# A change to a kernel

A Trainium2 kernel in raw Bass. Each change is traced through the code before it is run; then its result is given, and at the end why.

## The inputs

From the reference program:

~~~python
D_MODEL = 1024
BATCH = 1
SEQ = 256
DEPTH = 1
CHUNK = 64
Q_BLOCK = 128
RWKV_WIDTH = D_MODEL // 2
RWKV_HEAD = 64
RWKV_HEADS = RWKV_WIDTH // RWKV_HEAD
DECAY_LORA = 64
AAA_LORA = 64
GATE_LORA = 128
DIFF_WIDTH = D_MODEL - RWKV_WIDTH
DIFF_HEAD = 64
DIFF_HEADS = DIFF_WIDTH // (2 * DIFF_HEAD)
MEM_LEN = 256
XATTN_HEADS = 4
XATTN_HEAD = D_MODEL // XATTN_HEADS
N_EXPERTS = 32
TOP_K = 4
D_FF = D_MODEL
SWIGLU_LIMIT = 7.0
SWIGLU_ALPHA = 1.702
MOE_BLOCK = 256
NORM_EPS = 1e-5
GN_EPS = 64e-5
RWKV_COL_SIZES = (RWKV_WIDTH, RWKV_WIDTH, RWKV_WIDTH, DECAY_LORA, AAA_LORA, GATE_LORA)
SHIFT_COLS = sum(RWKV_COL_SIZES)
IN_COLS = SHIFT_COLS + 3 * DIFF_WIDTH
kernel_name = "hybrid_rwkv7_diffattn_moe_block"
_drawn_inputs = setup_inputs
def setup_inputs(seed: int = 0) -> dict:
    key = jax.random.key(seed)
    ks = iter(jax.random.split(key, 40))
    L, D, E, F = DEPTH, D_MODEL, N_EXPERTS, D_FF
    nrm = lambda shape, s: jax.random.normal(next(ks), shape, jnp.float32) * s
    ratio = jnp.linspace(0.0, 1.0, RWKV_WIDTH, dtype=jnp.float32)
    return {
        "x": nrm((BATCH, SEQ, D), 1.0),
        "mem": nrm((BATCH, MEM_LEN, D), 1.0),
        "norm1_g": 1.0 + nrm((L, D), 0.02),
        "w_in": nrm((L, D, IN_COLS), D ** -0.5),
        "mu_shift": jax.random.uniform(next(ks), (L, SHIFT_COLS), jnp.float32),
        "w0": (-6.5 + 5.0 * ratio ** 0.9)[None, :] + nrm((L, RWKV_WIDTH), 0.1),
        "w2": nrm((L, DECAY_LORA, RWKV_WIDTH), 0.1 * DECAY_LORA ** -0.5),
        "a0": nrm((L, RWKV_WIDTH), 0.1),
        "a2": nrm((L, AAA_LORA, RWKV_WIDTH), AAA_LORA ** -0.5),
        "g2": nrm((L, GATE_LORA, RWKV_WIDTH), GATE_LORA ** -0.5),
        "k_k": 0.85 + nrm((L, RWKV_WIDTH), 0.02),
        "k_a": 1.0 + nrm((L, RWKV_WIDTH), 0.02),
        "r_k": nrm((L, RWKV_HEADS, RWKV_HEAD), 0.1),
        "lnx_g": 1.0 + nrm((L, RWKV_WIDTH), 0.02),
        "lnx_b": nrm((L, RWKV_WIDTH), 0.02),
        "lam_q1": nrm((L, DIFF_HEAD), 0.1),
        "lam_k1": nrm((L, DIFF_HEAD), 0.1),
        "lam_q2": nrm((L, DIFF_HEAD), 0.1),
        "lam_k2": nrm((L, DIFF_HEAD), 0.1),
        "subln_g": 1.0 + nrm((L, 2 * DIFF_HEAD), 0.02),
        "w_out": nrm((L, D, D), D ** -0.5),
        "norm2_g": 1.0 + nrm((L, D), 0.02),
        "mem_norm_g": 1.0 + nrm((L, D), 0.02),
        "wq_x": nrm((L, D, D), D ** -0.5),
        "wkv_x": nrm((L, D, 2 * D), D ** -0.5),
        "wo_x": nrm((L, D, D), D ** -0.5),
        "norm3_g": 1.0 + nrm((L, D), 0.02),
        "router_w": nrm((L, D, E), D ** -0.5),
        "router_b": nrm((L, E), 0.01),
        "moe_w1": nrm((L, E, D, 2 * F), D ** -0.5),
        "moe_b1": nrm((L, E, 2 * F), 0.01),
        "moe_w2": nrm((L, E, F, D), F ** -0.5),
        "moe_b2": nrm((L, E, D), 0.01),
        "final_g": 1.0 + nrm((D,), 0.02),
    }
def setup_inputs(seed=0):
    import zlib
    import numpy as np
    out = dict(_drawn_inputs(seed))
    spreads = {}
    factors = {'w2': 4.234,
     'k_k': 4.781,
     'k_a': 2.906,
     'lnx_g': 2.67,
     'norm2_g': 5.141,
     'mem_norm_g': 4.244,
     'moe_b1': 38.543,
     'moe_b2': 44.625,
     'final_g': 8.089,
     'norm3_g': 3.971,
     'router_b': 8.0}
    for name, (base, spread) in spreads.items():
        noise = np.random.default_rng([zlib.crc32(name.encode()), seed]).standard_normal(out[name].shape)
        drawn = base * np.exp(spread * noise) if base else spread * noise
        out[name] = __import__('jax').numpy.asarray(drawn.astype(out[name].dtype))
    for name, factor in factors.items():
        out[name] = (out[name] * factor).astype(out[name].dtype)
    return out
~~~

## The kernel

This version passes the check below. Parts that the changes do not touch are left out, as marked.

~~~python
import itertools
from contextlib import ExitStack
import concourse.bass as bass
from concourse import mybir
F32 = mybir.dt.float32
BF16 = mybir.dt.bfloat16
I32 = mybir.dt.int32
U32 = mybir.dt.uint32
ALU = mybir.AluOpType
ACT = mybir.ActivationFunctionType
AX = mybir.AxisListType
P = 128
# ... lines 13 to 23 left out
E = 32
# ... lines 25 to 40 left out
SLOTS = 5
PER = 3
UNITS_ALL = PER * E
TURN = 5
FIRST = 11
PAIR = 2 * PER
# ... lines 47 to 64 left out
def program(nc, a, out):
    with ExitStack() as ctx:
# ... lines 67 to 75 left out
        arena = sb("arena", [P, NF])
# ... lines 77 to 164 left out
        queue = cut(R0 + 384, NT, E)
# ... lines 166 to 197 left out
        def piece(k, m):
            p = k % (2 * SLOTS + 1)
            if p == 2 * SLOTS:
# ... lines 201 to 203 left out
        def slot_of(n):
            return n if n < SLOTS else (n - 1) % SLOTS
# ... lines 206 to 265 left out
                place(f"{nm}{g}", 2 + g)
        for i in range(NT):
            place(f"Rh{i}", 6)
            place(f"yz{i}", 7)
        for u in (1, 2):
            place(f"sc{u}0", 0)
            place(f"sc{u}1", 1)
        for u in range(3):
            place(f"at{u}", 2)
            place(f"od{u}", 3)
        for c in range(NCH - 1):
            place(f"PP{c}", (4, 5, 6, 7)[c % 4])
        for i in range(NT):
            place(f"Y{i}0", 0)
            place(f"Y{i}1", 1)
            for c in range(4 * i, min(4 * i + 4, NCH - 1)):
                if c:
                    place(f"S{c}", 6 + c % 2)
        chunk("kv1", 4)
        chunk("kv2", 5)
        for i in range(NT):
            place(f"odT{i}", 2 + i)
        chunk("kv3")
        chunk("kv4")
        chunk("kv5")
        for i in range(NT):
            place(f"ynT{i}", 2 + i)
        for n in range(4):
            chunk(f"out{n}")
        chunk("kv6")
        for n in range(4):
            place(f"h1T{n}", 2 + n)
        for n in range(4):
            chunk(f"wq{n}")
        for n in range(XH // 2):
            for i in range(NT):
                place(f"xs{n}{i}", 2 + 2 * n + i)
        chunk("kv7")
        for n in range(XH // 2):
            for i in range(NT):
                place(f"xp{n}{i}", (6, 4)[n] + i)
        for n in range(XH // 2):
            for m in range(2):
                place(f"xo{n}{m}", (2, 6)[n] + m)
        for n in range(3):
            chunk(f"wo{n}")
        for i in range(NT):
            place(f"wo3{i}", i)
        where["wo3"] = where["wo31"]
        place("h2T01_0", 2)
        place("h2T01_1", 4)
        place("h2T2", 3)
        place("h2T3_0", 5)
        place("h2T3_1", 2)
        place("logit0", 6)
        place("logit1", 7)
        place("pos", 6)
        place("most", 7)
        place("gateT", 7)
        def begin(pe, name):
            b, k = where[name]
            if k > 1:
                pe.wait_ge(drained[b], k - 1)
            return ps[:, b, :]
        def done(ins, name):
            ins.then_inc(filled[where[name][0]], 1)
        def product(eng, name):
            b, k = where[name]
            eng.wait_ge(filled[b], k)
            return ps[:, b, :]
        def drain(ins, name):
            ins.then_inc(drained[where[name][0]], 1)
        def taken(eng, name):
            b, k = where[name]
            eng.wait_ge(drained[b], k)
        apart = dict(zip((f"wo{m}" for m in range(4)), (XT0, XT0 + 3 * SLOT, P0, AR0)))
        def home(n):
            return cut(apart[ORDER[n]], SLOT) if ORDER[n] in apart else ring[:, n % PRE, :]
        landed = [sem(f"slot{s}_landed") for s in range(PRE)]
        place_landed = [sem(f"place{p}_landed") for p in range(2 * SLOTS)]
# ... lines 346 to 352 stand in the diff
            return prm[:, r:r + n].unsqueeze(2).to_broadcast([P, n, P])
        block = ctx.enter_context(nc.Block())
        @block.sync
        def _(sp):
            sp.dma_start(prm[:, :], a["rows"]).then_inc(sem("rows_in"), 16)
            thirds = ((0, 2), (2, 4), (4, KC))
            w1v, w2v = a["moe_w1"], a["moe_w2"]
            H = UNIT // 2
            def unit(n, half=None):
                e, t = n // PER, n % PER
                if n >= UNITS_ALL - PAIR:
                    m, t = PAIR_ORDER[n - (UNITS_ALL - PAIR)]
                    e = E - 2 + m
                src, dst = (w1v[e, t] if t < 2 else w2v[e]), units[slot_of(n)]
                return (dst, src) if half is None else (dst[:, half * H:(half + 1) * H], src[:, half * H:(half + 1) * H])
            def load(n, half=None):
                sp.dma_start(*unit(n, half)).then_inc(place_landed[2 * slot_of(n) + (half or 0)], 16)
            def released(n, half=1):
                e, t = n // PER, n % PER
                if t == 0:
                    sp.wait_ge(eused, 3 * e + half + 1)
                elif t == 1 and half == 0:
                    sp.wait_ge(sem("between_used"), 4 * e + 4)
                elif half == 0:
                    sp.wait_ge(eused, 3 * e + 3)
                else:
                    sp.wait_ge(sem("hid_filled" if t == 1 else "yy_filled"), e + 1)
            early = [1, 4]
            for n, (w, part) in enumerate(PRE_CHUNKS.values()):
                if n >= PRE and ORDER[n] not in apart:
                    product(sp, ORDER[n - PRE])
                if ORDER[n] == "wo0":
                    product(sp, "out3")
                if ORDER[n] == "wo2":
                    product(sp, "kv7")
                    load(0)
                    for i in range(NT):
                        product(sp, f"xp1{i}")
                if ORDER[n] == "wo3":
                    sp.wait_ge(sem("cross_through"), 1)
                if n == 0:
                    for m, (k0, k1) in enumerate(thirds):
                        sp.dma_start(xT[:, k0:k1, :].rearrange("p k t -> p (k t)"), a["x_turned"][:, k0 * T:k1 * T]).then_inc(sem(f"xT_part{m}_in"), 16)
                        sp.dma_start(home(n)[:, k0 * WCOL:k1 * WCOL], a[w][part][:, k0 * WCOL:k1 * WCOL])\
                          .then_inc(sem(f"in2_part{m}_landed") if m else landed[0], 16)
                    for i in range(NT):
                        sp.dma_start(h[:, i, :], a["x"][0, i * P:(i + 1) * P, :]).then_inc(sem(f"x{i}_in"), 16)
                    continue
                sp.dma_start(home(n), a[w][part]).then_inc(sem(f"{ORDER[n]}_landed") if ORDER[n] in apart else landed[n % PRE], 16)
                if n == 1:
                    sp.dma_start(memN[:, :, :], a["mem"][0].rearrange("(i p) d -> p i d", p=P)).then_inc(sem("mem_in"), 16)
                if n == 2:
                    sp.dma_start(memT.rearrange("p k t -> p (k t)"), a["mem_turned"]).then_inc(sem("memT_in"), 16)
                    sp.dma_start(lora[0:64, :], a["w2"][0]).then_inc(sem("lora_in"), 16)
                    sp.dma_start(lora[64:128, :], a["a2"][0]).then_inc(sem("lora_in"), 16)
                    sp.dma_start(g2s[:, :], a["g2"][0]).then_inc(sem("lora_in"), 16)
                    sp.dma_start(rws[:, :, :], a["router_w"][0].rearrange("(k p) e -> p k e", p=P)).then_inc(sem("router_in"), 16)
                    sp.dma_start(rbs[:, :], a["router_b"]).then_inc(sem("router_in"), 16)
                    sp.dma_start(lamv.rearrange("p m k -> p (m k)"), a["lam_rows"]).then_inc(sem("lam_in"), 16)
                if ORDER[n] in ("out3", "wq0"):
                    if ORDER[n] == "out3":
                        sp.wait_ge(sem("mixers_through"), 1)
                        sp.wait_ge(sem("yT_ready"), NT)
                    load(early.pop(0))
            assert not early
            sp.wait_ge(sem("yy_ready"), 1)
            for c in range(2):
                sp.dma_start(yy[c * BLK:c * BLK + E, :], a["moe_b2"][0][:, c * 512:(c + 1) * 512]).then_inc(sem("b2_in"), 16)
            for g in range(4):
                sp.dma_start(b1a[g * E:(g + 1) * E, :], a["moe_b1"][0][:, g * 512:(g + 1) * 512]).then_inc(sem("b1_in"), 16)
            def quarter(n, half, m):
                src = unit(n, half)[1][:, m * SLOT:(m + 1) * SLOT]
                landing = sem(f"spare{m}_landed") if (2 * n + half) % 11 == 10 else sem("unit5_rest_landed") if m else place_landed[0]
                sp.dma_start(piece(2 * n + half, m), src).then_inc(landing, 16)
            def half_unit(n, half):
                p = 2 * n + half - 11
                dst = units[p // 2][:, p % 2 * H:(p % 2 + 1) * H]
                sp.dma_start(dst, unit(n, half)[1]).then_inc(place_landed[p], 16)
            quarter(SLOTS, 0, 0)
            load(2)
            product(sp, "wo0")
            load(3, 0)
            product(sp, "wo3")
            sp.wait_ge(sem("most_squares_ready"), NT)
            load(3, 1)
            quarter(SLOTS, 0, 1)
            def load_last():
                for n in range(UNITS_ALL - PAIR, UNITS_ALL):
                    yield n
                    load(n, 0)
                    load(n, 1)
            dst, src = piece(2 * SLOTS + 1, 0), unit(SLOTS, 1)[1]
            for m in range(2):
                sp.wait_ge(sem("between_used"), m + 1)
                cols = slice(m * F, (m + 1) * F)
                sp.dma_start(dst[:, cols], src[:, cols]).then_inc(sem("unit5_rest_landed") if m else place_landed[0], 16)
            sp.wait_ge(eused, 1)
            quarter(SLOTS, 1, 1)
            for n in range(SLOTS + 1, FIRST):
                for half in range(2):
                    released(*divmod(2 * n + half - 11, 2))
                    if n == FIRST - 1 and half:
                        for m in range(2):
                            quarter(n, half, m)
# ... lines 457 to 464 stand in the diff
            for n in load_last():
                released(n - SLOTS)
            sp.wait_ge(sem("npass_ready"), 1)
            np_ = sp.value_load(npass[0:1, 0:1], min_val=1, max_val=PASSES)
            with sp.If(np_ > 1):
                with sp.Fori(1, np_) as q:
                    sp.wait_ge(sem("yy_filled"), q * E)
                    def released_again(n):
                        e, t = n // PER, n % PER
                        if t == 0:
                            sp.wait_ge(eused, q * (3 * E) + (3 * e + 2))
                        else:
                            sp.wait_ge(sem("hid_filled" if t == 1 else "yy_filled"), q * E + (e + 1))
                    for n in range(SLOTS):
                        if n == 3:
                            load(n, 0)
                            load(n, 1)
                        else:
                            load(n)
                    for half in range(2):
                        if half:
                            released_again(0)
                        for m in range(2):
                            quarter(SLOTS, half, m)
                    for n in range(SLOTS + 1, FIRST):
                        released_again((2 * n + 1 - 11) // 2)
                        for half in range(2):
                            if n == FIRST - 1 and half:
                                for m in range(2):
# ... lines 494 to 500 stand in the diff
                        released_again(n - SLOTS)
            sp.dma_start(fing[:, :], a["final_g"].unsqueeze(0).to_broadcast([P, D])).then_inc(sem("fing_in"), 16)
            for c in range(2):
                sp.wait_ge(sem("y0_ready"), c + 1)
                sp.dma_start(out[0, 0:P, c * 512:(c + 1) * 512], y[:, 0, c * 512:(c + 1) * 512]).then_inc(sem("out_written"), 16)
            sp.wait_ge(sem("out_written"), 32)
            sp.wait_ge(sem("out1_written"), 32)
        @block.gpsimd
        def _(pool):
            g = nc.gpsimd
            n = [0]
            def link(ins):
                n[0] += 1
                ins.then_inc(sem("pool_step"), 1)
                pool.wait_ge(sem("pool_step"), n[0])
            link(g.memset(ident[:, :], 0.0))
            link(g.affine_select(out=ident[:, :], in_=ident[:, :], compare_op=ALU.not_equal, fill=1.0, base=0,
                                 pattern=[[-1, P]], channel_multiplier=1))
            pool.sem_inc(sem("ident_ready"), 1)
            g.memset(ones[:, :], 1.0).then_inc(sem("ones_ready"), 1)
            link(g.memset(onesbd[:, :], 1.0))
            link(g.affine_select(out=onesbd[:, 0:HD], in_=onesbd[:, 0:HD], compare_op=ALU.is_ge, fill=0.0, base=HD - 1,
                                 pattern=[[0, HD]], channel_multiplier=-1))
            link(g.affine_select(out=onesbd[:, HD:P], in_=onesbd[:, HD:P], compare_op=ALU.is_ge, fill=0.0, base=-HD,
                                 pattern=[[0, HD]], channel_multiplier=1))
            link(g.memset(keep[:, :], 1.0))
            link(g.memset(keep[:, 0:T:CH], 0.0))
            link(g.memset(masks[:, :, :], 1.0))
            for m in range(4):
                v = masks[:, m, :].rearrange("p (c t) -> p c t", t=CH)
                link(g.affine_select(out=v, in_=v, compare_op=ALU.is_ge, fill=0.0, base=0,
                                     pattern=[[-CH, P // CH], [0, CH]], channel_multiplier=1))
                link(g.affine_select(out=v, in_=v, compare_op=ALU.is_ge, fill=0.0, base=CH - 1 if m else SUB - 1,
                                     pattern=[[CH, P // CH], [0, CH]], channel_multiplier=-1))
                if m:
                    w = masks[:, m, :]
                    link(g.affine_select(out=w, in_=w, compare_op=ALU.is_ge, fill=0.0, base=-1 if m == 2 else 0,
                                         pattern=[[1, P]], channel_multiplier=-1))
                else:
                    link(g.affine_select(out=v, in_=v, compare_op=ALU.is_ge, fill=0.0, base=-SUB,
                                         pattern=[[0, P // CH], [1, CH]], channel_multiplier=0))
            link(g.memset(tri[:, :], 1.0))
            link(g.affine_select(out=tri[:, :], in_=tri[:, :], compare_op=ALU.is_ge, fill=0.0, base=-1,
                                 pattern=[[1, P]], channel_multiplier=-1))
            link(g.iota(iota[:, :].rearrange("p (a b) -> p a b", a=2), [[0, 2], [1, BLK]], base=0, channel_multiplier=0,
                        allow_small_or_imprecise_dtypes=True))
            link(g.iota(iotaE[:, :], [[1, E]], base=0, channel_multiplier=0, allow_small_or_imprecise_dtypes=True))
            link(g.memset(hsel[:, :, :], 0.0))
            for j in range(NP):
                link(g.memset(hsel[0:HD, j, 2 * j:2 * j + 1], 1.0))
                link(g.memset(hsel[HD:P, j, 2 * j + 1:2 * j + 2], 1.0))
            link(g.memset(hselT[:, :, :], 0.0))
            hv = hselT[:, :, :].rearrange("p j (q c) -> p j q c", q=2)
            link(g.affine_select(out=hv, in_=hv, compare_op=ALU.not_equal, fill=1.0, base=0,
                                 pattern=[[-2, NP], [-1, 2], [0, HD]], channel_multiplier=1))
            link(g.memset(identE[:, :], 0.0))
            for q in range(4):
                link(g.affine_select(out=identE[:, 0:E], in_=identE[:, 0:E], compare_op=ALU.not_equal, fill=1.0, base=-q * E,
                                     pattern=[[-1, E]], channel_multiplier=1))
                link(g.affine_select(out=identE[:, E:E + 1], in_=identE[:, E:E + 1], compare_op=ALU.not_equal, fill=1.0, base=-q * E,
                                     pattern=[[0, 1]], channel_multiplier=1))
            link(g.memset(XTb[:, :, :, :], 0.0))
            pool.sem_inc(sem("const_ready"), 1)
            product(pool, "ksum")
            link(g.memset(X16[:, :, :], 0.0))
            g.affine_select(out=X16[:, :, :], in_=X16[:, :, :], compare_op=ALU.not_equal, fill=1.0, base=0,
                            pattern=[[1, SUB], [-1, SUB]], channel_multiplier=0).then_inc(sem("X16_unit"), 1)
        @block.scalar
        def _(act):
            s = nc.scalar
            n = [0]
            def link(ins):
                n[0] += 1
                ins.then_inc(sem("act_step"), 1)
                act.wait_ge(sem("act_step"), n[0])
            def sumsq(src, col):
                for i in range(NT):
                    link(s.activation(squares[:, :], src[:, i, :], ACT.Square, accum_out=st[:, col + i:col + i + 1]))
                act.sem_inc(sem("stat_ready"), 1)
            act.wait_ge(sem("ones_ready"), 1)
# ... lines 581 to 782 left out
            with act.Fori(0, np_) as q:
                with act.Fori(0, E - 1) as e:
                    it = act.snap(q * E + e)
# ... lines 786 to 789 left out
                it = act.snap(q * E + (E - 1))
# ... lines 791 to 793 left out
            for n, i in enumerate((1, 0)):
                act.wait_ge(sem(f"sum{i}_ready"), act.snap(np_ * 2))
# ... lines 796 to 806 left out
        def _(pe):
# ... lines 808 to 1177 left out
            taken(pe, "h2T2")
            router(0, range(0, 6))
            wo3(1, range(2, 3))
            taken(pe, "h2T3_0")
            router(0, range(6, KC))
            wo3(1, range(3, KC))
            router(1, range(0, 6))
            pe.wait_ge(sem("h_cols_ready"), 9)
            turn_cols("h2T3_1", [(6, 1), (7, 1)])
            taken(pe, "h2T3_1")
            router(1, range(6, KC))
            pe.wait_ge(sem("mask_ready"), 1)
            pos = begin(pe, "pos")
            t.matmul(pos[:, 0:E], tri[:, :], mask[:, 0, :], start=True, stop=True)
            t.matmul(pos[:, E:2 * E], ones[:, :], mask[:, 0, :], start=True, stop=False)
            for i in range(NT):
                taken(pe, f"wo3{i}")
            unit_rows = ident[:, :].bitcast(BF16)
            for b in range(4):
                t.matmul(ps[:, b, :].rearrange("p (a t) -> p a t", a=2), unit_rows[:, 0:P], unit_rows.unsqueeze(1).to_broadcast([P, 2, T]),
                         start=True, stop=True).then_inc(sem("sums_opened"), 1)
            def bias(it):
                pe.wait_ge(sem("onehot_ready"), it + 1)
                pe.wait_ge(sem("lin_read"), it + 1)
                for b in range(2):
                    for c in range(2):
                        g = slice((2 * b + c) * E, (2 * b + c + 1) * E)
                        t.matmul(ps[c * BLK:(c + 1) * BLK, 4 + b, :], onehot[g, :], b1a[g, :], start=True, stop=False,
                                 tile_position=((2 * b + c) * E, c * BLK), skip_group_check=True)
            pe.wait_ge(sem("mask_ready"), 2)
            done(t.matmul(pos[:, E:2 * E], tri[:, :], mask[:, 1, :], start=False, stop=True), "pos")
            most = begin(pe, "most")
            t.matmul(most[0:1, 0:E], ones[:, 0:1], mask[:, 0, :], start=True, stop=False)
            done(t.matmul(most[0:1, 0:E], ones[:, 0:1], mask[:, 1, :], start=False, stop=True), "most")
            pe.wait_ge(sem("b1_in"), 64)
            bias(0)
            def gather():
                for i in range(NT):
                    for c in range(2):
                        ins = t.matmul(ps[c * BLK:(c + 1) * BLK, 6, :], sel[:, i, :], h[:, i, c * 512:(c + 1) * 512],
                                       start=(i == 0), stop=(i == NT - 1), skip_group_check=True)
                ins.then_inc(sem("xe_filled"), 1)
            def gather_turned():
                for k in range(KC):
                    col = (k % 4) * P + (k // 4) * BLK
                    for i in range(NT):
                        ins = t.matmul(ps[:, 6, col:col + BLK], h[:, i, k * P:(k + 1) * P], sel[:, i, :], start=(i == 0), stop=(i == NT - 1))
                ins.then_inc(sem("xe_filled"), 1)
            def gather_turn():
                for m in range(4):
                    ins = t.transpose(ps[:, 6, m * P:(m + 1) * P], xe[:, m * P:(m + 1) * P], ident[:, :])
                ins.then_inc(sem("xeT_filled"), 1)
            def gate_turn(bank=7):
                for i in range(NT):
                    ins = t.transpose(ps[:, bank, i * P:(i + 1) * P], selg[:, i, :], ident[:, :])
                ins.then_inc(sem("GT_filled"), 1)
            def scatter():
                for i in range(NT):
                    for c in range(2):
                        rows = slice(c * BLK, (c + 1) * BLK)
                        t.matmul(ps[:, 2 * i + c, :], GT[rows, i * P:(i + 1) * P], yy[rows, :], start=False, stop=False,
                                 skip_group_check=True)
            taken(pe, "pos")
            pe.wait_ge(sem("sel_ready"), 2)
            gather_turned()
            pe.wait_ge(sem("gates_ready"), 1)
            o = begin(pe, "gateT")
            for i in range(NT):
                ins = t.transpose(o[:, i * P:(i + 1) * P], selg[:, i, :], ident[:, :])
            done(ins, "gateT")
            pe.wait_ge(sem("npass_ready"), 1)
            np_ = pe.value_load(npass[0:1, 0:1], min_val=1, max_val=PASSES)
            def arrived(n, landed_before):
                u = (n - 1) % SLOTS
                pe.wait_ge(unit_landed[u], landed_before * 16 + ((n - FIRST) // SLOTS + 3) * 16)
                return lambda m: units[u][:, m * SLOT:(m + 1) * SLOT]
            def place_filled(k, q_):
                p, c = (k, 1) if k < 2 * SLOTS else (k - 11, first_uses[k - 11] + 1)
                pe.wait_ge(place_landed[p], q_ * (16 * pass_uses[p]) + 16 * c)
            def spare_filled(m, c, q_):
# ... lines 1258 to 1264 stand in the diff
                            spare_filled(m, 2, q_)
                    elif n == 3 or n >= SLOTS:
                        place_filled(2 * n + 1, q_)
                    if n == SLOTS:
                        pe.wait_ge(sem("unit5_rest_landed"), q_ * 16 + 32)
                if n == SLOTS:
                    for m in range(2):
                        spare_filled(m, 1, q_)
                else:
                    place_filled(2 * n, q_)
                return lambda m: piece(2 * n + m // 2, m % 2), rest
            def first_layer(w, u, before_rest=lambda: None):
                for k in range(4 * u, 4 * u + 4):
                    if k % 4 == 2:
                        before_rest()
                    for b in range(2):
                        for c in range(2):
                            f0 = b * F + c * 512
                            col = (k % 4) * P + (k // 4) * BLK
                            ins = t.matmul(ps[c * BLK:(c + 1) * BLK, 4 + b, :], xeT[:, col:col + BLK], w(k % 4)[:, f0:f0 + 512],
                                           start=False, stop=(k == KC - 1), skip_group_check=True)
                        if k == 0:
                            ins.then_inc(sem("between_used"), 1)
                    if k in (1, 3):
                        ins.then_inc(eused, 1)
                    if k in (2, 5):
                        ins.then_inc(sem("between_used"), 1)
                if u:
                    ins.then_inc(sem("hid_filled"), 1)
            def move_and_gather(it, begun=None):
                pe.wait_ge(sem("GT_ready"), it + 1)
                pe.wait_ge(sem("yy_ready"), it + 1)
                if begun is not None:
                    pe.wait_ge(sem("sums_begun"), 4)
                    pe.wait_ge(sem("yy_begun"), begun)
                scatter()
                pe.wait_ge(sem("selg_ready"), it * 2 + 2)
                gate_turn()
                pe.wait_ge(sem("sel_ready"), it * 2 + 4)
                gather()
            def turn_hidden(it, src=ac, bank=7):
                pe.wait_ge(sem("ac_ready"), it + 1)
                for m in range(4):
                    ins = t.transpose(ps[:, bank, m * P:(m + 1) * P], src[:, m * P:(m + 1) * P], ident[:, :])
                ins.then_inc(sem("acT_filled"), 1)
            def turn_gathered(taken_up):
                pe.wait_ge(sem("xe_ready"), taken_up)
                gather_turn()
            def second_layer(w, src=acT, before_rest=lambda: None):
                for k in range(KC):
                    if k == 4:
                        before_rest()
                    col = (k % 4) * P + (k // 4) * BLK
                    for c in range(2):
                        f0 = k % 2 * D + c * 512
                        ins = t.matmul(ps[c * BLK:(c + 1) * BLK, 7, :], src[:, col:col + BLK], w(k // 2)[:, f0:f0 + 512],
                                       start=(k == 0), stop=(k == KC - 1), skip_group_check=True)
                    if k == 3:
                        ins.then_inc(eused, 1)
                ins.then_inc(sem("yy_filled"), 1)
            def expert(it, weights_of, local, begun=None):
                pe.wait_ge(sem("xeT_ready"), it + 1)
                for u in range(2):
                    w, rest = weights_of(u)
                    first_layer(w, u, rest)
                move_and_gather(it, begun)
                pe.wait_ge(sem("GT_ready"), it + 2)
                turn_hidden(it)
                turn_gathered(local)
                bias(it + 1)
                w, rest = weights_of(2)
                pe.wait_ge(sem("acT_ready"), it + 1)
                second_layer(w, acT, rest)
# ... lines 1338 to 1344 stand in the diff
                move_and_gather(it)
                pe.wait_ge(sem("GT_ready"), it + 2)
                turn_hidden(it)
                turn_gathered(pe.snap(q_ * (E - 1) + (E - 1)))
                bias(nxt)
                pe.wait_ge(sem("xeT_ready"), nxt + 1)
                first_layer(arrived(2, landings), 0, rest(2))
                first_layer(arrived(3, landings), 1, rest(3))
                pe.wait_ge(sem("acT_ready"), it + 1)
                second_layer(arrived(4, landings), acT, rest(4))
                pe.wait_ge(sem("gate_ready"), nxt + 1)
                turn_hidden(nxt, ac2, 4)
                pe.wait_ge(sem("yy_ready"), nxt + 1)
                scatter()
                pe.wait_ge(sem("selg_ready"), nxt * 2 + 2)
                pe.wait_ge(sem("lin_read"), nxt + 2)
                gate_turn(5)
                pe.wait_ge(sem("acT_ready"), nxt + 1)
                second_layer(arrived(5, landings), acT2, rest(5))
                pe.wait_ge(sem("GT_ready"), nxt + 2)
                bias(nxt + 1)
                pe.wait_ge(sem("yy_ready"), nxt + 2)
                for i in (1, 0):
                    for c in range(2):
                        rows = slice(c * BLK, (c + 1) * BLK)
                        t.matmul(ps[:, 2 * i + c, :], GT[rows, i * P:(i + 1) * P], yy[rows, :], start=False, stop=True,
                                 skip_group_check=True).then_inc(sem(f"sum{i}_ready"), 1)
                pe.wait_ge(sem("sel_ready"), nxt * 2 + 4)
                gather_turned()
            def landings_before(q_, turns):
                return pe.snap(q_ * pass_uses[0] + turns)
            with pe.Fori(0, np_) as q_:
                for j in range(TURN):
                    expert(pe.snap(q_ * E + j), lambda u: arrived_first(PER * j + u, q_), pe.snap(q_ * (E - 1) + (j + 1)),
                           None if j else pe.snap(q_ * 2 + 2))
                with pe.Fori(1, E // TURN) as r:
                    landings = landings_before(q_, r * PER)
                    first = pe.snap(q_ * E + r * TURN)
                    for j in range(TURN):
                        expert(pe.snap(first + j) if j else first, lambda u: (arrived(PER * j + u, landings), lambda: None),
                               pe.snap(q_ * (E - 1) + r * TURN + (j + 1)))
                last_pair(pe.snap(q_ * E + (E - 2)), pe.snap(q_ * E + (E - 1)), landings_before(q_, E // TURN * PER), q_)
        @block.vector
        def _(dve):
            v = nc.vector
            n = [0]
            def link(ins):
                n[0] += 1
                ins.then_inc(sem("dve_step"), 1)
                dve.wait_ge(sem("dve_step"), n[0])
            def dlink(ins, name):
                drain(ins, name)
                taken(dve, name)
            four = lambda x: x.rearrange("p (h k) -> p h k", h=4)
            two = lambda x: x.rearrange("p (a b) -> p a b", a=2)
            def rsqrt(y, x, s1, s2):
                link(v.tensor_scalar(s1, x, -0.5, None, ALU.mult))
                link(v.tensor_scalar(y.bitcast(I32), x.bitcast(I32), -0.5, 1597463007.0, ALU.mult, ALU.add))
                for _ in range(3):
                    link(v.tensor_tensor(s2, y, y, ALU.mult))
                    link(v.tensor_tensor(s2, s2, s1, ALU.mult))
                    link(v.scalar_tensor_tensor(out=y, in0=s2, scalar=1.5, in1=y, op0=ALU.add, op1=ALU.mult))
            def rstd(c0, c1, width, eps):
                x = st[:, c0:c1]
                link(v.tensor_scalar(x, x, 1.0 / width, eps, ALU.mult, ALU.add))
                rsqrt(x, x, wk[:, 0:c1 - c0], wk[:, 32:32 + c1 - c0])
            def spread(nm, c0, diag):
                rstd(c0, c0 + NT, D, EPS)
                for i in range(NT):
                    ins = v.tensor_scalar(diag[:, i, :], ident[:, :], st[:, c0 + i:c0 + i + 1], None, ALU.mult)
                ins.then_inc(sem(f"{nm}_diag_ready"), 1)
            def scale_turned(nm, dst, g, then):
                o = product(dve, f"{nm}_factors")[:, 0:T]
                for k in range(KC):
                    r = ROW[g] + k
                    ins = v.scalar_tensor_tensor(out=dst[:, k, :], in0=dst[:, k, :], scalar=prm[:, r:r + 1], in1=o,
                                                 op0=ALU.mult, op1=ALU.mult)
                    then(k, ins)
            dve.wait_ge(sem("rows_in"), 16)
            for k in range(KC):
# ... lines 1425 to 1787 left out
            def gates(it, e, q_):
                dve.wait_ge(sem("post_ready"), q_ + 1)
# ... lines 1790 to 1813 left out
            with dve.Fori(0, np_) as q_:
                dve.wait_ge(sem("xe_filled"), dve.snap(q_ * E + 1))
# ... lines 1816 to 1818 left out
                dve.wait_ge(sem("yy_begun"), q_ * 2 + 1)
                v.memset(lim[:, :], 0.0).then_inc(sem("yy_begun"), 1)
                dve.wait_ge(sem("yy_begun"), q_ * 2 + 2)
# ... lines 1822 to 1824 left out
                with dve.Fori(0, E - 2) as e:
                    it = dve.snap(q_ * E + e)
                    gates(it, e, q_)
                    choice(it)
                    swiglu(it, e, gg, sg, ac)
                    dve.wait_ge(sem("xeT_filled"), dve.snap(q_ * (E - 1) + e + 1))
                    take_block()
                    take_second(it)
                it, nxt = dve.snap(q_ * E + (E - 2)), dve.snap(q_ * E + (E - 1))
                gates(it, E - 2, q_)
                choice(it)
                swiglu(it, E - 2, gg, sg, ac)
                dve.wait_ge(sem("xeT_filled"), dve.snap(q_ * (E - 1) + (E - 1)))
                take_block()
                gates(nxt, E - 1, q_)
# ... lines 1840 to 1895 left out
~~~

## The check

Each version is built for the chip and then run in the instruction-level simulator with its race detector on. The run must end, and the outputs must be finite and agree with the reference within bounds. A version can fail by a data race, a semaphore race, a deadlock, NaN or inf, wrong values, a read of memory that it has not written, or a refusal by the build. The simulator fills memory that was never written with NaN and refuses most reads of bytes that still belong to an earlier tile.

## Change 1, to the kernel above

~~~diff
--- before.py
+++ after.py
@@ -346,7 +346,7 @@
         unit_landed = place_landed[0::2]
         first_uses = [1 if p % 2 == 0 or p == 7 else 0 for p in range(2 * SLOTS)]
         whole = (UNITS_ALL - FIRST) // SLOTS
-        pass_uses = [2 + whole if p % 2 == 0 else first_uses[p] + (3 if p == 9 else 2) for p in range(2 * SLOTS)]
+        pass_uses = [2 + whole if p % 2 == 0 else first_uses[p] + (4 if p == 9 else 3) for p in range(2 * SLOTS)]
         eused = sem("expert_units_used")
         def gbc(name, n0, n):
             r = ROW[name] + n0
@@ -457,8 +457,10 @@
                     else:
                         half_unit(n, half)
             for n in range(FIRST, FIRST + SLOTS):
+                released(n - SLOTS - 1, 1)
+                load(n, 0)
                 released(n - SLOTS, 0)
-                load(n)
+                load(n, 1)
             for n in range(FIRST + SLOTS, UNITS_ALL - PAIR):
                 released(n - SLOTS)
                 load(n)
@@ -494,7 +496,11 @@
                                     quarter(n, half, m)
                             else:
                                 half_unit(n, half)
-                    for n in range(FIRST, UNITS_ALL - PAIR):
+                    for n in range(FIRST, FIRST + SLOTS):
+                        released_again(n - SLOTS)
+                        load(n, 0)
+                        load(n, 1)
+                    for n in range(FIRST + SLOTS, UNITS_ALL - PAIR):
                         released_again(n - SLOTS)
                         load(n)
                     for n in load_last():
@@ -1258,7 +1264,9 @@
                 pe.wait_ge(sem(f"spare{m}_landed"), q_ * 32 + 16 * c)
             def arrived_first(n, q_):
                 if n >= FIRST:
-                    return arrived(n, pe.snap(q_ * pass_uses[0])), lambda: None
+                    p = 2 * ((n - 1) % SLOTS) + 1
+                    return arrived(n, pe.snap(q_ * pass_uses[0])), \
+                        lambda: pe.wait_ge(place_landed[p], q_ * (16 * pass_uses[p]) + 16 * (first_uses[p] + 2))
                 def rest():
                     if n == FIRST - 1:
                         for m in range(2):
@@ -1338,7 +1346,7 @@
             def last_pair(it, nxt, landings, q_):
                 def rest(n):
                     p = 2 * ((n - 1) % SLOTS) + 1
-                    return lambda: pe.wait_ge(place_landed[p], q_ * (16 * pass_uses[p]) + 16 * (first_uses[p] + (3 if n == 5 else 2)))
+                    return lambda: pe.wait_ge(place_landed[p], q_ * (16 * pass_uses[p]) + 16 * (first_uses[p] + (4 if n == 5 else 3)))
                 pe.wait_ge(sem("xeT_ready"), it + 1)
                 first_layer(arrived(0, landings), 0, rest(0))
                 first_layer(arrived(1, landings), 1, rest(1))
~~~

### Trace

1. Hunks in the diff's order.
 - `pass_uses`: each odd place's count per pass rises by one (place 9 from `first_uses+3` to `+4`, the other odd places from `+2` to `+3`).
 - SP, first pass, units 11 to 15: each whole load becomes `load(n, 0)` on `place_landed[2*slot]` and `load(n, 1)` on `place_landed[2*slot+1]`, with a new `released(n - SLOTS - 1, 1)` in front.
 - SP, later passes: units 11 to 15 are split in the same way, and units from 16 to 89 stay whole.
 - PE `arrived_first`, `n >= FIRST`: the no-op rest becomes a wait on the odd place.
 - PE `last_pair`, `rest`: thresholds rise by one.

2. Slots and places. `slot_of(n)` is `(n - 1) % SLOTS` for n >= 5, so units 11, 12, 13, 14, 15 go to slots 0, 1, 2, 3, 4. The odd places are 1, 3, 5, 7, 9. A whole `load(n)` has `half or 0` = 0, so it counts only on the even place.

3. Is the new `pass_uses` right? In one pass place 1 receives unit 6 half 0 (`p = 2n+half-11` = 1), unit 11 half 1 and unit 91 half 1: three, with `first_uses[1] = 0`. Place 7 adds unit 3 half 1: four = 1+3. Place 9 receives unit 10 half 0, unit 15 half 1, unit 90 half 1 and unit 95 half 1: four = 0+4. Even places keep one first use, one piece and 85/5 = 17 later units: 19 = `2 + whole`. The totals match.

4. Do the new releases protect the old bytes? After the eleven-place rotation, slot s holds unit n-6 half 1 in its first half and unit n-5 half 0 in its second.
 - n = 11: `released(5, 1)` has e=1, t=2 and waits `yy_filled >= 2`, so unit 5 has been read. `released(6, 0)` waits `eused >= 7`, the k=1 increment of expert 2, which ends the reads of unit 6 half 0.
 - n = 12: `released(6, 1)` waits `eused >= 8`, the k=3 increment. `released(7, 0)` waits `between_used >= 12`. That semaphore rises by 2 at k=0 and by 1 at each of k=2 and k=5, four per expert, so 12 is k=5 of expert 2.
 - n = 13: `hid_filled >= 3`, then `eused >= 9`, which is second-layer k=3.
 - n = 14: `yy_filled >= 3`, then `eused >= 10`.
 - n = 15: `released(9, 1)` waits `eused >= 11`, then `released(10, 0)` waits `between_used >= 16`.
 The Trainium skill's PSUM page says matmuls start and complete in program order, so these counts cover the earlier reads too. The overwrites are protected.

5. Later passes: `released_again(n - SLOTS)` waits for the whole of unit n-5, which PE reads after unit n-6. Both halves are free there as well. Whether `np_` exceeds 1 for these inputs is decided in lines left out.

6. Can the added SP waits stall? `released(5, 1)` needs expert 1 finished. Units 3, 4, 5 are issued before this point and unit 11 is not needed until expert 3. For n=15, `between_used >= 16` needs expert 3's units 9 and 10, issued earlier. No cycle forms.

7. Does PE wait for both halves of units 11 to 14? The prologue runs `for j in range(TURN)` with `PER * j + u`, so n covers 0 to 14. For n=11 at q=0, `arrived` waits place 0 for `(0+3)*16` = 48: unit 0, the unit 5 piece, and unit 11 half 0. The new rest waits place 1 for `16*(0+2)` = 32: unit 6 half 0 and unit 11 half 1. Unit 11 has t=2, and `second_layer` calls `before_rest()` at k=4, just before `w(2)`. Units 12 and 13 use `first_layer`, which calls it at `k % 4 == 2`. For n=14, p = 2*3+1 = 7 and the threshold is 16*3 = 48: unit 3 half 1, unit 9 half 0 and unit 14 half 1. Each `p` is local to its own call, so the lambda keeps the right value.

8. Which code consumes unit 15? `range(FIRST, FIRST + SLOTS)` includes 15, but the prologue stops at 14. Unit 15 is expert 5, taken by `pe.Fori(1, E // TURN)` at r=1, j=0, u=0, through `(arrived(PER * j + u, landings), lambda: None)`. There `landings` = 0*19 + 1*3 = 3 and `arrived(0, 3)` has u = (-1) % 5 = 4. It waits `unit_landed[4]`, which is place 8, for 3*16 + ((0-11)//5 + 3)*16 = 48 + 0 = 48.

9. What makes place 8 reach 48? Unit 4 gives 16, unit 9 half 1 gives 32 and `load(15, 0)` gives 48. The second half is `load(15, 1)` and counts on place 9 only. The rest callback is a no-op, so `first_layer` at k=2 and k=3 reads `units[4][:, 2*SLOT:4*SLOT]`, the bytes `load(15, 1)` writes, with no wait on place 9.

10. Does another wait order that DMA before the reads? SP issues it after place 8's third increment was already requested. The skill's DMA page makes the completion semaphore the order available to a kernel author. Its strongly ordered increment covers earlier writes on an engine, and `load(15, 0)` comes before the half in question. PE's other landing waits before unit 15 are for units up to 14, all issued earlier. `released(10, 0)` holds the DMA's issue, not its completion. The `xeT_ready`, `GT_ready` and `acT_ready` waits concern DVE, ACT and PE work; the printed lines give none of these a wait on place 9. Place 9 is next waited on in `last_pair`, at n=0 for 16*3 = 48.

11. Consequence downstream: SP's `load(20)` overwrites all of slot 4 after `released(15)`, `eused >= 17`. That follows PE's reads but not the landing of `load(15, 1)`, so two DMA writes to the second half are unordered as well.

12. Middle and last trips. At r=1, j=0, u=1, unit 16 is a whole load on place 0, and `arrived(1, 3)` waits 3*16 + ((1-11)//5+3)*16 = 48+16 = 64: four uses. Units to 89 are also whole. In `last_pair`, n=0 (unit 90) needs place 9 at 48: units 10, 15, 90. n=5 (unit 95) needs 64. n=1 (unit 91) needs place 1 at 48: units 6, 11, 91. These agree with the schedule.

13. Weighing. Unit 15 is split but consumed by a path that waits only for its first half. By time the half would probably have landed, since it is issued during expert 3 and read in expert 5, so finite correct values are likely. The missing order exists on every schedule, however, and the first pass always reaches it. The forecast is a race report between the unit 15 second-half DMA and PE's weight reads (or the following DMA into slot 4).

Verdict before the run: it fails with a data race (chance of passing: 4 in 100).

### Result

The version failed with a data race.

~~~text
RaceCondition: Single-core race (core 0)
READ(arena) without proper synchronization with prior op WRITE(arena) that updates place9_landed to 32, but this READ only waited on place9_landed >= 16. The prior op is SDMA packets on HWDGE queue of SP (qSPDynamicHW) engines 0,1,2,3,4,5,6,7,8,9,10,11,12,13,14,15 (#86 on engine 0).
Prior Instruction I-198 :  SP DMACopy wait:S[between_used]>=16 out=[dt.float32@arena_set+20992:[[25088, 128], [1, 4096]]] in=[dt.float32@in_moe_w1_set+10489856:[[8192, 128], [1, 4096]]] queue=qSPDynamicHW mode=Copy oob_is_err=True cce_op=AluOpType.bypass single_packet=False ant_dge_precooked=True  update:S[place9_landed]+=16
Current Instruction I-3388 :  PE Matmult out=[dt.float32@ps_set+2048:[[4096, 64], [1, 512]]] in=[dt.float32@arena_set+20992:[[25088, 128], [1, 512]], dt.float32@arena_set+12032:[[25088, 128], [1, 64]]] start_tensor_calc=False stop_tensor_calc=False tile_size=(128, 64) tile_position=(0, 0) 
~~~

## Trying a fix

Step 9 found it: I-198 is `load(15, 1)`, raising `place9_landed` to 32; I-3388 is the k=2 matmul at the same 20992, ordered only by unit 10's wait for 16. A repair can make unit 15's no-op rest wait for 32, keeping the split.

~~~diff
--- before.py
+++ after.py
@@ -1386,9 +1386,12 @@
                     expert(pe.snap(q_ * E + j), lambda u: arrived_first(PER * j + u, q_), pe.snap(q_ * (E - 1) + (j + 1)),
                            None if j else pe.snap(q_ * 2 + 2))
+                def rest_of_split():
+                    pe.wait_ge(place_landed[9], q_ * (16 * pass_uses[9]) + 16 * (first_uses[9] + 2))
                 with pe.Fori(1, E // TURN) as r:
                     landings = landings_before(q_, r * PER)
                     first = pe.snap(q_ * E + r * TURN)
                     for j in range(TURN):
-                        expert(pe.snap(first + j) if j else first, lambda u: (arrived(PER * j + u, landings), lambda: None),
+                        expert(pe.snap(first + j) if j else first,
+                               lambda u: (arrived(PER * j + u, landings), rest_of_split if j == 0 and u == 0 else lambda: None),
                                pe.snap(q_ * (E - 1) + r * TURN + (j + 1)))
                 last_pair(pe.snap(q_ * E + (E - 2)), pe.snap(q_ * E + (E - 1)), landings_before(q_, E // TURN * PER), q_)
~~~

PE now waits for `place9_landed` at q_*64 + 32 before k=2 reads unit 15's second half, and `load(20)` follows those reads through `eused`. Trips r=2 to 5 repeat an already satisfied wait; unit 90's increment to 48 comes only after `hid_filled` reaches 29, so it is ordered after them. Both halves of units 11 to 14 are already awaited. The remaining risk is a left-out line or the added expression in the inner loop. Chance of passing: 91 in 100.

The patched version passed the check.

The pass confirms that unit 15's second half now lands before PE reads it. The patched version was not run on a chip, and whether the run reached a second pass rests on left-out lines, so the `q_` term is not confirmed by the pass alone. The patch cures the fault and keeps every split. It gives up no overlap between reads of the first half and the second half's load; in trips r=2 to 5 the wait is redundant.

## Why change 1 failed

The deciding rule comes from the code and the Trainium skill's DMA page: a DMA's full completion count shows that its data has landed, and the count of a DMA issued before it does not. Before the change unit 15 was one whole `load(n)`, so the count that `arrived` waits for covered both halves and a no-op rest was enough.

A chip lacks this order too and could use stale weights. The DMA is issued about two experts ahead, so visible harm may be rare (not run).

The trace in hindsight. The forecast was right, and steps 8 and 9 decided it; both hold. Step 11's second unordered pair, `load(15, 1)` against `load(20)`, is closed in the patched version by the same wait: PE waits for the second half before the reads that bring `eused` to 17. Step 10 spoke of DVE and ACT work partly in left-out lines; the message settles that doubt. Step 13's likely timing is a guess, not run.

To carry over. When a load is split so that its second half counts on another semaphore, list each unit whose load is split and check that every path that reads it is ordered after each half's count before it reads that half, especially where the producer's loop range and the consumer's prologue end at different units.
